# A change to a kernel

A Trainium2 kernel in Tile. Each change is traced through the code before it is run; then its result is given, and at the end why.

## The inputs

From the reference program:

~~~python
D_MODEL = 2048
BATCH = 1
SEQ = 256
DEPTH = 1
DEC_BATCH = 8
DEC_SEQ = 1
PAST_LEN = 256
PAGE_SIZE = 128
W_A = 2048
N_A_GROUPS = 8
A_GROUP = W_A // N_A_GROUPS
CHUNK = 128
W_B = 2048
N_B_BLOCKS = 16
B_BLOCK = W_B // N_B_BLOCKS
CONV_W = 4
C_RG = 8.0
N_HEADS = 16
HEAD_DIM = 128
N_KV = 4
N_IDX_HEADS = 16
IDX_DIM = 64
TOPK_MAX = 256
QBLOCK = 128
N_BRANCH = 3
EPS = 1e-6
SPLIT_SIZES = (W_A, W_A, W_A, W_B, W_B, N_HEADS * HEAD_DIM, N_KV * HEAD_DIM, N_KV * HEAD_DIM, N_IDX_HEADS * IDX_DIM, IDX_DIM, N_IDX_HEADS, N_HEADS * HEAD_DIM, N_BRANCH * D_MODEL)
N_IN = sum(SPLIT_SIZES)
kernel_name = 'hybrid_gmlp_rglru_dsa_decode_step'
_drawn_inputs = setup_inputs
def setup_inputs(seed: int = 0) -> dict:
    kit = iter(jax.random.split(jax.random.key(seed), 40))
    f32 = jnp.float32
    def nrm(shape, s=1.0):
        return jax.random.normal(next(kit), shape, f32) * s
    n_pages = PAST_LEN // PAGE_SIZE
    n_phys = (DEC_BATCH * n_pages * 5) // 4
    a_c = jax.random.uniform(next(kit), (DEPTH, W_B), f32, 0.9, 0.999)
    p = a_c ** (1.0 / C_RG)
    perm = jax.random.permutation(next(kit), n_phys)
    return {
        'x_prompt': nrm((BATCH, SEQ, D_MODEL)),
        'x_sample': nrm((DEC_BATCH, DEC_SEQ, D_MODEL)),
        'c_prompt': nrm((BATCH, D_MODEL)),
        'c_sample': nrm((DEC_BATCH, D_MODEL)),
        'cache_k': nrm((DEPTH, n_phys, PAGE_SIZE, N_KV, HEAD_DIM)),
        'cache_v': nrm((DEPTH, n_phys, PAGE_SIZE, N_KV, HEAD_DIM)),
        'cache_kidx': nrm((DEPTH, n_phys, PAGE_SIZE, IDX_DIM)),
        'state_conv': nrm((DEPTH, DEC_BATCH, CONV_W - 1, W_B)),
        'state_h': nrm((DEPTH, DEC_BATCH, W_B), 0.5),
        'page_table': perm[:DEC_BATCH * n_pages].reshape(DEC_BATCH, n_pages).astype(jnp.int32),
        'w_mod': nrm((DEPTH, D_MODEL, 3 * D_MODEL), 0.5 * D_MODEL ** -0.5),
        'b_mod': nrm((DEPTH, 3 * D_MODEL), 0.01),
        'g_pre': 1.0 + nrm((DEPTH, D_MODEL), 0.02),
        'w_in': nrm((DEPTH, D_MODEL, N_IN), D_MODEL ** -0.5),
        'g_v': 1.0 + nrm((DEPTH, W_A), 0.02),
        'w_s': nrm((DEPTH, N_A_GROUPS, CHUNK, CHUNK), CHUNK ** -0.5),
        'b_s': nrm((DEPTH, N_A_GROUPS, CHUNK), 0.01),
        'w_conv': nrm((DEPTH, CONV_W, W_B), CONV_W ** -0.5),
        'b_conv': nrm((DEPTH, W_B), 0.01),
        'w_rg_a': nrm((DEPTH, N_B_BLOCKS, B_BLOCK, B_BLOCK), B_BLOCK ** -0.5),
        'b_rg_a': nrm((DEPTH, W_B), 0.01),
        'w_rg_x': nrm((DEPTH, N_B_BLOCKS, B_BLOCK, B_BLOCK), B_BLOCK ** -0.5),
        'b_rg_x': nrm((DEPTH, W_B), 0.01),
        'lam': jnp.log(p) - jnp.log1p(-p),
        'w_pa': nrm((DEPTH, W_A, D_MODEL), W_A ** -0.5),
        'w_pb': nrm((DEPTH, W_B, D_MODEL), W_B ** -0.5),
        'w_pc': nrm((DEPTH, N_HEADS * HEAD_DIM, D_MODEL), (N_HEADS * HEAD_DIM) ** -0.5),
        'w_out': nrm((DEPTH, D_MODEL, D_MODEL), D_MODEL ** -0.5),
        'g_post': 1.0 + nrm((DEPTH, D_MODEL), 0.02),
    }
def setup_inputs(seed=0):
    import zlib
    import numpy as np
    out = dict(_drawn_inputs(seed))
    spreads = {}
    factors = {'g_pre': 2.709,
     'g_v': 7.583,
     'b_s': 8.0,
     'b_rg_a': 37.181,
     'b_rg_x': 26.454,
     'g_post': 23.345,
     'b_conv': 3.097}
    for name, (base, spread) in spreads.items():
        noise = np.random.default_rng([zlib.crc32(name.encode()), seed]).standard_normal(out[name].shape)
        drawn = base * np.exp(spread * noise) if base else spread * noise
        out[name] = jnp.asarray(drawn.astype(out[name].dtype))
    for name, factor in factors.items():
        out[name] = (out[name] * factor).astype(out[name].dtype)
    return out
~~~

## The kernel

This version passes the check below. Parts that the changes do not touch are left out, as marked.

~~~python
from collections import defaultdict
from contextlib import ExitStack
import concourse.bass as bass
import concourse.tile as tile
from concourse import mybir
from concourse._compat import with_exitstack
F32 = mybir.dt.float32
F32R = mybir.dt.float32r
I32 = mybir.dt.int32
AF = mybir.ActivationFunctionType
OP = mybir.AluOpType
PSUM = bass.MemoryType.PSUM
P = 128
D = 2048
KB = D // P
NP = 256
NS = 8
T = NP + NS
PAGES = 2
N_PHYS = 20
KEYS = 257
EPS = 1e-6
FILL = -3.0e38
TAKEN = -3.4e38
MASKED = -1.0e30
TOPK = 64
SCALE = 128.0 ** -0.5
U, VA, ZA, XB, ZB, Q, K, V, QI, KI, WI, ZC, GM = (
    0, 2048, 4096, 6144, 8192, 10240, 12288, 12800, 13312, 14336, 14400, 14416, 16464)
ORDER = [("ki", 0)]
ORDER += [("k", j) for j in range(4)] + [("v", j) for j in range(4)] + [("qi", j) for j in range(8)]
ORDER += [("va", j) for j in range(KB)] + [("q", j) for j in range(KB)] + [("zc", j) for j in range(KB)]
ORDER += [x for j in range(KB) for x in (("g2", j), ("pc", j))]
ORDER += [x for j in range(KB) for x in (("u", j), ("za", j))]
ORDER += [x for j in range(KB) for x in (("g0", j), ("pa", j))]
ORDER += [x for j in range(KB) for x in (("xb", j), ("zb", j), ("g1", j - 1)) if x[1] >= 0]
ORDER += [("g1", KB - 1)] + [("pb", j) for j in range(KB)] + [("out", j) for j in range(KB)]
EARLY = 32
PIECES = [(0, 1), (1, 1), (2, 2), (4, 4), (8, 4), (12, 4)]
FOLLOW = [[(0, 0, 1), (8, 0, 1), (16, 0, 1)],
          [(0, 1, 1), (24, 0, 2), (8, 1, 1), (28, 0, 2), (16, 1, 1)]]
FOLLOW += [[(j, k0, nk) for j in range(0, EARLY, 8 // nk)] for k0, nk in PIECES[2:]]
GATES = [(0, 8), (8, 8)]
NRAW = 6
AHEAD = 2
NEAR = 60
CUT = 2
MOD_BY = 22
BATCH = [1, 2, 2, 4, 4, 4, 4, 4]
def _mods():
    out, off = [], 0
    for width in [256 * nk for _, nk in PIECES] + [128 * nk for _, nk in GATES]:
        per = max(1, 1024 // width)
        out.append([])
        for k in range(0, KB, per):
            out[-1].append((width, list(range(k, k + per)), off))
            off += width * per * P
    return out
MODS = _mods()
def _stream():
    items, n = [("m", 0, i) for i in range(len(MODS[0]))], 0
    for q, units in enumerate(FOLLOW):
        ms = [("m", q + 1, i) for i in range(len(MODS[q + 1]))] if q + 1 < len(PIECES) else []
        done = 0
        for x, (j, k0, nk) in enumerate(units):
            while done < len(ms) and (x == 2 if q == 0 else done * MOD_BY * len(units) <= x * EARLY * len(ms)):
                items.append(ms[done])
                done += 1
            items.append(("w", n, [(t, k0, nk) for t in range(j, j + 8 // nk)]))
            n += 1
        assert done == len(ms)
    gate = [("m", q, i) for q in range(len(PIECES), len(MODS)) for i in range(len(MODS[q]))]
    units = 0
    for j in range(EARLY, len(ORDER)):
        for k0 in (0, 8):
            items.append(("w", n, [(j, k0, 8)]))
            n += 1
            if gate and ORDER[j][0] in ("u", "za", "g0", "pa"):
                if units % 16 in (2, 4, 6, 8):
                    items.append(gate.pop(0))
                units += 1
    assert not gate
    return items
STREAM = _stream()
C_GPRE, C_GV, C_GPOST, C_BMOD, C_BCONV, C_WCONV, C_BA, C_BX, C_LAM, C_SH, C_SC, C_END = (
    0, 16, 32, 48, 96, 112, 176, 192, 208, 224, 352, 736)
class Tasks:
    def __init__(self):
        self.at = defaultdict(list)
        self.now = 0
    def spawn(self, gen, delay=1):
        self.at[self.now + delay].append(gen)
    def run(self):
        for gen in self.at.pop(self.now, []):
            d = next(gen, None)
            if d is not None:
                self.at[self.now + d].append(gen)
        self.now += 1
    def drain(self):
        while self.at:
            self.run()
@with_exitstack
def trunk_kernel(ctx: ExitStack, tc: tile.TileContext, a: dict, o: dict):
    nc = tc.nc
    act, dve, pool, pe, sp = nc.scalar, nc.vector, nc.gpsimd, nc.tensor, nc.sync
    const = ctx.enter_context(tc.tile_pool(name="const", bufs=1))
    big = ctx.enter_context(tc.tile_pool(name="big", bufs=6))
    wpool = ctx.enter_context(tc.tile_pool(name="wpool", bufs=1))
    work = ctx.enter_context(tc.tile_pool(name="work", bufs=1))
    ps = ctx.enter_context(tc.tile_pool(name="ps", bufs=1, space=PSUM))
    phase = ExitStack()
    ctx.enter_context(tc.manual_schedule())
    def slot(name, dt=F32, shape=(P, KB, T)):
        return big.tile(list(shape), dt, name=name, tag="big")
    def w(name, n=T, dt=F32):
        return work.tile([P, n], dt, name=name, tag="w", bufs=12)
    def acc(name):
        return ps.tile([P, 512], F32, name=name, tag="acc", bufs=3)
    def pss(name):
        return ps.tile([P, 512], F32, name=name, tag="s", bufs=3)
    def pst(name):
        return ps.tile([P, 512], F32, name=name, tag="t", bufs=2)
    copy = lambda out, x, scale=1.0: act.activation(out, x, AF.Copy, scale=scale)
    mul = lambda out, x, y: dve.tensor_tensor(out, x, y, OP.mult)
    add = lambda out, x, y: dve.tensor_tensor(out, x, y, OP.add)
# ... lines 126 to 128 left out
    ct = const.tile([P, KB, 9], F32, name="ct")
    sp.dma_start(ct.rearrange("p k r -> p (k r)"), a["cT"])
    par = const.tile([P, C_END], F32, name="par")
    cpad = const.tile([P, KB, 32], F32, name="cpad")
    pool.memset(cpad, 0.0)
    ones = const.tile([P, P], F32, name="ones")
    dve.memset(ones, 1.0)
    warm = pst("warm")
    for _ in range(40):
        pe.matmul(warm[:, 0:P], ones, ones, start=True, stop=True)
    jp = w("jp", P, I32)
    pool.iota(jp, pattern=[[1, P]], base=0, channel_multiplier=-1)
    ident = const.tile([P, P], F32, name="ident")
    dve.tensor_scalar(ident, jp, 0.0, None, op0=OP.is_equal)
    def prm(c, k, n=1):
        return par[:, c + k:c + k + n]
    mA = const.tile([P, KB, 9], F32, name="mA")
    mB = const.tile([P, KB, 9], F32, name="mB")
    mG = const.tile([P, KB, 9], F32, name="mG")
    bsc1 = const.tile([P, KB], F32, name="bsc1")
    hb = const.tile([P, 2 * KB], F32, name="hb")
    sqacc = const.tile([P, T], F32, name="sqacc")
    vsr = const.tile([P, KB, NS], F32, name="vsr")
    rowc = const.tile([P, 16], F32, name="rowc")
    xs = const.tile([P, KB, NS], F32, name="xs")
# ... lines 154 to 160 left out
    cp = phase.enter_context(tc.tile_pool(name="attn", bufs=1))
    def ctile(name, shape, dt=F32, bufs=1):
        return cp.tile(list(shape), dt, name=name, tag=name, bufs=bufs)
# ... lines 164 to 170 left out
    rep = ctile("rep", [16, NS, 16])
    dve.tensor_copy(rep, ident[0:16, None, 0:16].to_broadcast([16, NS, 16]))
    blk = ctile("blk", [P, NS])
    dve.memset(blk, 1.0)
# ... lines 175 to 182 left out
    items = STREAM
    m0 = len(MODS[0])
    RAW = {}
    S = {}
    rawx = slot("rawx", shape=(P, 4, 8 * P))
    free = {"w": [wpool.tile([P, 8 * P], F32, name=f"raw{n}") for n in range(NRAW)],
            "m": [wpool.tile([P, 8 * P], F32, name=f"rawm{n}") for n in range(4)]}
    extra = [rawx[:, n, :] for n in range(4)]
    free["m"] += extra
    lent = max(i for i, it in enumerate(items) if it[0] == "m" and it[1] < len(PIECES))
    ahead = {x: [i for i, it in enumerate(items) if it[0] == x] for x in "wm"}
    resting, units = [], [0]
    def next_load(now):
        while resting and resting[0][0] < now:
            r = resting.pop(0)[1]
            if ahead["m"] and (ahead["m"][0] <= lent or not any(r is x for x in extra)):
                free["m"].append(r)
        if ahead["m"] and ahead["m"][0] > lent:
            free["m"] = [x for x in free["m"] if not any(x is y for y in extra)]
        return min((ahead[x][0] for x in "wm" if ahead[x] and free[x]), default=None)
    def load(i):
        it = items[i]
        ahead[it[0]].pop(0)
        r = RAW[i] = free[it[0]].pop(0)
        if it[0] == "m":
            width, ks, off = MODS[it[1]][it[2]]
            n = width * len(ks)
            sp.dma_start(r[:, :n], bass.AP(tensor=a["wmod"].tensor, offset=off, ap=[[n, P], [1, n]]))
        else:
            sp.dma_start(r, a["wall"][it[1]])
    def used(i):
        r = RAW.pop(i)
        if items[i][0] == "m":
            resting.append((units[0], r))
        else:
            free["w"].append(r)
        return r
    NEAR = 60
    SPLIT = {}
    n_split = [0]
    todo = []
    def split_plan(n=AHEAD):
        if ahead["w"] and ahead["w"][0] <= NEAR:
            n = min(n, 1)
        while len(SPLIT) <= n:
            i = n_split[0]
            if i < len(items) and items[i][0] == "m":
                n_split[0] += 1
                continue
            if i not in RAW:
                return
            n_split[0] += 1
            wh = wpool.tile([P, 8 * P], F32R, name="wh", tag="wh", bufs=AHEAD + 1)
            wl = wpool.tile([P, 8 * P], F32R, name="wl", tag="wl", bufs=AHEAD + 1)
            SPLIT[i] = (wh, wl)
            m = 8 * P // CUT
            todo.extend((i, wh, wl, slice(c, c + m)) for c in range(0, 8 * P, m))
    def split_high(n=0):
        i, wh, _, c = todo[n]
        copy(wh[:, c], RAW[i][:, c])
    def split_low():
        i, wh, wl, c = todo.pop(0)
        sub(wl[:, c], RAW[i][:, c], f32(wh[:, c]))
        if c.stop == 8 * P:
            used(i)
    def split_some(n=None):
        for _ in range(len(todo) if n is None else min(n, len(todo))):
            split_high()
            split_low()
    def rstd(out, x, more=None):
        n = out.shape[1]
        v, t = w("nv")[:, 0:n], w("nt")[:, 0:n]
        dve.tensor_scalar(v, x, 1.0 / D, EPS, op0=OP.mult, op1=OP.add)
        if more is not None:
            stt(v, more, 1.0 / D, v, OP.mult, OP.add)
        act.activation(out, v, AF.Sqrt)
        dve.reciprocal(out, out)
        mul(t, out, out)
        stt(t, t, -0.5, v, OP.mult, OP.mult)
        stt(out, t, 1.5, out, OP.add, OP.mult)
    def rstd_rows(sums):
        p = pss("rsP")
        for c, lo in enumerate((0, P, T - P)):
            for i, x in enumerate(sums):
                pe.matmul(p[:, c:c + 1], x[:, lo:lo + P], ones[:, 0:1], start=i == 0, stop=i == len(sums) - 1,
                          skip_group_check=True)
        r, dg = w("rr")[:, 0:3], w("dg")
        rstd(r, p[:, 0:3])
        dve.tensor_scalar(dg[:, 0:P], ident, r[:, 0:1], None, op0=OP.mult)
        dve.tensor_scalar(dg[:, P:NP], ident, r[:, 1:2], None, op0=OP.mult)
        dve.tensor_scalar(dg[:, NP:T], ident[:, P - NS:P], r[:, 2:3], None, op0=OP.mult)
        yield
        p = pss("rbP")
        pe.matmul(p[:, 0:T], ones, dg, start=True, stop=True)
        yield p[:, 0:T]
    xr = slot("xr")
    for i in range(4):
        sp.dma_start(xr[:, 4 * i:4 * i + 4, :], a["xT"][:, 4 * i:4 * i + 4, :])
    while (i := next_load(0)) is not None:
        load(i)
        if i == 1:
            sp.dma_start(par[:, 0:C_SH], a["par"][:, 0:C_SH])
    sp.dma_start(par[:, C_SH:C_END], a["par"][:, C_SH:C_END])
    sp.dma_start(pti, bass.AP(tensor=a["pt"].tensor, offset=0, ap=[[0, P], [1, 16]]))
    act.activation(w("warm")[:, 0:1], ones[:, 0:1], AF.Sqrt)
    sums = [sqacc, w("sqacc2")]
    for k in range(KB):
        s = w("xsq")
        act.activation(sums[k] if k < 2 else s, xr[:, k, :], AF.Square)
        if k > 1:
            add(sums[k % 2], sums[k % 2], s)
    def norm_x():
        add(sqacc, sums[0], sums[1])
        rows = rstd_rows([sqacc])
        next(rows)
        yield
        S["r"] = next(rows)
        yield
        copy(sqacc, S["r"])
        S["r"] = sqacc
    norm = norm_x()
    pool.tensor_copy(xs, xr[:, :, NP:T])
    dve.tensor_scalar(bsc1, prm(C_BMOD, KB, KB), 1.0, None, op0=OP.add)
    dve.tensor_scalar(hb, prm(C_BA, 0, 2 * KB), 0.5, None, op0=OP.mult)
    hh = slot("hh", F32R)
    hl = slot("hl", F32R)
    part = [slot("part0"), slot("part1")]
    tasks = Tasks()
    MOD = {}
    held = []
    done_h = set()
    def groups_of(q):
        width = MODS[q][0][0]
        groups = min(4, width // P)
        return groups, width // groups
    def mod_products(q, m, r):
        width, ks, _ = MODS[q][m]
        groups, n = groups_of(q)
        if m == 0:
            MOD[q] = pst("pmod")
        for x, k in enumerate(ks):
            for g in range(groups):
                c = x * width + g * n
                pe.matmul(MOD[q][32 * g:32 * g + 32, 0:n], cpad[:, k, :], r[:, c:c + n],
                          start=k == 0, stop=k == KB - 1, skip_group_check=True)
    def mod_item(i):
        _, q, m = items[i]
        held.append(i)
        if len(held) < BATCH[q]:
            return
        for x in held:
            mod_products(q, items[x][2], used(x))
        held.clear()
        if m == len(MODS[q]) - 1:
            if q == 0:
                piece = mod_piece(q)
                next(piece)
                next(norm)
                split_plan(0)
                split_high(0)
                for _ in piece:
                    pass
                for n in range(1, CUT):
                    split_high(n)
                for n in range(CUT):
                    split_low()
                next(norm, None)
            elif q < len(PIECES):
                tasks.spawn(mod_piece(q), 0)
                if q == len(PIECES) - 1:
                    tasks.spawn(gather_kix(), 0)
            else:
                tasks.spawn(mod_gate(q - len(PIECES)), 1)
    def mod_turn(q, ms):
        groups, n = groups_of(q)
        r = 32 * groups
        pt = pss("modT")
        for b in range(n // P):
            pe.transpose(pt[:, b * P:b * P + r], ms[0:r, b * P:(b + 1) * P], ident[0:r, 0:r])
        return pt[:, 0:n].rearrange("p (b g r) -> p b g r", b=n // P, g=4)
    def mod_rows(q):
        groups, n = groups_of(q)
        ms = w("ms")
        copy(ms[0:32 * groups, 0:n], MOD.pop(q)[0:32 * groups, 0:n])
        return ms
    def by_k(x, g):
        return x.rearrange("p (g b) r -> p b g r", g=g)
    def by_k1(x, g):
        b = x.shape[1] // g
        return x.rearrange("p (g b) -> p b g", g=g)[:, :, :, None].to_broadcast([P, b, g, 9])
    def mod_piece(q):
        k0, nk = PIECES[q]
        ms = mod_rows(q)
        yield 1
        pt = mod_turn(q, ms)
        ks = slice(k0, k0 + nk)
        g = groups_of(q)[0] // 2
        add(by_k(mB[:, ks, :], g), pt[:, :, 0:g, 0:9], by_k1(prm(C_BMOD, k0, nk), g))
        add(by_k(mA[:, ks, :], g), pt[:, :, g:2 * g, 0:9], by_k1(bsc1[:, ks], g))
        mul(mA[:, ks, :], mA[:, ks, :], prm(C_GPRE, k0, nk)[:, :, None].to_broadcast([P, nk, 9]))
        r = S["r"]
        ts, samples = {}, w("hsm")[:, 0:nk * NS].rearrange("p (k b) -> p k b", k=nk)
        for k in range(k0, k0 + nk + 1):
            if k < k0 + nk:
                t = ts[k] = w("h_")
                stt(t[:, 0:NP], xr[:, k, 0:NP], mA[:, k, 0:1], r[:, 0:NP], OP.mult, OP.mult)
                act.activation(hh[:, k, 0:NP], t[:, 0:NP], AF.Identity, bias=mB[:, k, 0:1])
                if k == k0:
                    mul(samples, xr[:, ks, NP:T], mA[:, ks, 1:9])
                    mul(samples, samples, r[:, None, NP:T].to_broadcast([P, nk, NS]))
                    add(samples, samples, mB[:, ks, 1:9])
                    copy(hh[:, ks, NP:T], samples)
            if k > k0:
                stt(hl[:, k - 1, 0:NP], ts[k - 1][:, 0:NP], mB[:, k - 1, 0:1], f32(hh[:, k - 1, 0:NP]), OP.add,
                    OP.subtract)
                if k == k0 + 1:
                    sub(hl[:, ks, NP:T], samples, f32(hh[:, ks, NP:T]))
                done_h.add(k - 1)
            yield 1
    def mod_gate(q):
        k0, nk = GATES[q]
        ms = mod_rows(len(PIECES) + q)
        yield 1
        pt = mod_turn(len(PIECES) + q, ms)
        ks = slice(k0, k0 + nk)
        add(by_k(mG[:, ks, :], 4), pt[:, :, :, 0:9], by_k1(prm(C_BMOD, 2 * KB + k0, nk), 4))
        mul(mG[:, ks, :], mG[:, ks, :], prm(C_GPOST, k0, nk)[:, :, None].to_broadcast([P, nk, 9]))
    def gather_kix():
        S["pages"] = nc.values_load_multi_w_load_instructions(
            pti[0:1, :], engines=[mybir.EngineType.SP], min_val=0, max_val=N_PHYS - 1,
            skip_runtime_bounds_check_because="a page table holds pages of the caches")[1]
        kix = S["kix"] = slot("kix", shape=(P, NS, KEYS))
        for i in range(NS * PAGES):
            b, g = divmod(i, PAGES)
            sp.dma_start(kix[:, b, g * P:(g + 1) * P], a["cidx"][bass.ds(S["pages"][i] * P, P), :])
            yield 1
    kT = ctile("kT", [P, 4, T])
# ... lines 420 to 431 left out
    def at(name, n=384, bufs=4):
        return cp.tile([P, n], F32, name=name, tag="at", bufs=bufs)
    def post_ki(j, src):
        copy(wiT, src[0:16])
        copy(kiT[64:P, :], src[64:P])
        sp.dma_start(kiT[0:64, :], kiT[64:P, :])
        act.dma_start(o["ki"], kiT[64:P, :])
# ... lines 439 to 441 left out
        for c in range(2):
            pe.transpose(p[:, c * 16:c * 16 + 16], wiT[:, c * P:(c + 1) * P], ident[0:16, 0:16])
        pe.matmul(p[:, 32:32 + NS], rep.rearrange("p b h -> p (b h)"), wiT[:, NP:T], start=True, stop=True,
                  skip_group_check=True)
        dve.tensor_scalar(wn.rearrange("p c h -> p (c h)"), p[:, 0:32], 1.0 / 32, None, op0=OP.mult)
        stt(wsel, p[:, 32:32 + NS], 1.0 / 32, blk, OP.mult, OP.mult)
        yield 2
        copy(kih, kiT[:, 0:NP])
        sub(kil, kiT[:, 0:NP], f32(kih))
        pool.tensor_copy(S["kix"][0:64, :, 256], kiT[0:64, NP:T])
    def post_k(j, src):
        copy(kT[:, j, :], src)
        if j == 3:
            act.dma_start(o["k"], kT)
        return
        yield
    def post_v(j, src):
        vt = w("vt")
        copy(vt, src)
        act.dma_start(o["v"][j], vt)
        yield 1
        p = pst("vP")
        for c in range(2):
            pe.transpose(p[:, c * P:(c + 1) * P], vt[:, c * P:(c + 1) * P], ident)
        pe.transpose(p[0:NS, 256:384], vt[:, NP:T], ident)
        dve.tensor_copy(vn[:, :, j * P:(j + 1) * P], p[:, 0:256].rearrange("p (c d) -> p c d", c=2))
        dve.tensor_copy(vs8[:, j * P:(j + 1) * P], p[0:NS, 256:384])
        if j == 3:
            yield 2
            p = pst("vsP")
            pe.matmul(p, sel.rearrange("b c r -> b (c r)"), vs8, start=True, stop=True)
            copy(vsb, p)
    def post_qi(j, src):
        qs = src[:, NP:T].rearrange("p (c s) -> p c s", c=4)
# ... lines 476 to 480 left out
        for e in range(2):
            h, g = slice(64 * e, 64 * e + 64), slice(64 - 64 * e, P - 64 * e)
            copy(qq[e][h], src[h, 0:NP])
            pool.tensor_tensor(qq[e][g], src[h, 0:NP], f32(qq[e][h]), OP.subtract)
        yield 2
        lg = [pss("lgP") for _ in range(2)]
        for e in range(2):
            for lo, hi in ((0, P), (P, NP)):
                for x in (kih, kil):
                    pe.matmul(lg[e][:, lo:lo + hi], qq[e][:, lo:hi], x[:, 0:hi], start=x is kih, stop=x is kil,
                              skip_group_check=True)
        for e in range(2):
            r = at("relu")
            act.activation(r, lg[e][:, 0:384], AF.Relu)
            hd = 2 * j + e
            for c, (lo, hi) in enumerate(((0, P), (P, 384))):
                if hd == 0:
                    dve.tensor_scalar(score[:, lo:hi], r[:, lo:hi], wn[:, c, 0:1], None, op0=OP.mult)
                else:
                    stt(score[:, lo:hi], r[:, lo:hi], wn[:, c, hd:hd + 1], score[:, lo:hi], OP.mult, OP.add)
        if j == 7:
            tasks.spawn(top_k(), 1)
    def causal(x, fill):
        pool.affine_select(x[:, 0:P], x[:, 0:P], [[-1, P]], OP.is_ge, fill, base=0, channel_multiplier=1)
        pool.affine_select(x[:, P:384], x[:, P:384], [[-1, NP]], OP.is_ge, fill, base=P, channel_multiplier=1)
    def top_k():
        causal(score, FILL)
        p = pss("slP")
        for s in range(2):
            for c in range(4):
                b = 2 * c + s
                pe.matmul(p[32 * c:32 * c + 32, 0:KEYS], qipad[:, c, 32 * s:32 * s + 32], S["kix"][:, b, :],
                          start=s == 0, stop=s == 1, skip_group_check=True)
        sr = at("srelu")
        act.activation(sr[:, 0:KEYS], p[:, 0:KEYS], AF.Relu)
        yield 1
        p = pst("ssP")
        pe.matmul(p[0:NS, 0:KEYS], wsel, sr[:, 0:KEYS], start=True, stop=True)
        copy(ss, p[0:NS, 0:KEYS])
        mx = [ctile(f"mx{i}", [P, 8]) for i in range(3)]
        for r in range(TOPK // 8):
# ... lines 522 to 526 left out
        causal(bias, MASKED)
        S["gkv"] = [slot(f"gkv{i}", shape=(P, NS, 2, 2, P)) for i in range(2)]
        tasks.spawn(gather(0), 1)
        yield 1
# ... lines 531 to 538 left out
        p = pst("brP")
        pe.matmul(p[:, 0:KEYS], sel.rearrange("b c r -> b (c r)"), ss, start=True, stop=True)
        copy(biasr, p[:, 0:KEYS])
    def post_va(j, src):
        if j == 0:
            S["vA"] = slot("vA", shape=(P, 2, D))
        g = w("ga")
        act.activation(g, src, AF.Gelu_apprx_tanh)
        s = w("gsq")
        act.activation(s, g, AF.Square)
        if j == 0:
            pool.tensor_copy(sqacc, s)
        else:
            pool.tensor_tensor(sqacc, sqacc, s, OP.add)
        pool.tensor_copy(vsr[:, j, :], g[:, NP:T])
        yield 2
        p = pst("vaP")
        for c in range(2):
            pe.transpose(p[:, c * P:(c + 1) * P], g[:, c * P:(c + 1) * P], ident)
        copy(S["vA"][:, :, j * P:(j + 1) * P], p[:, 0:256].rearrange("p (c d) -> p c d", c=2))
        if j == KB - 1:
            yield 56
            p = pst("vnP")
            for c in range(2):
                pe.matmul(p[:, c:c + 1], sqacc[:, c * P:(c + 1) * P], ones[:, 0:1], start=True, stop=True,
                          skip_group_check=True)
            pe.matmul(p[:, 2:2 + NS], ones, sqacc[:, NP:T], start=True, stop=True, skip_group_check=True)
            r = const.tile([P, 10], F32, name="vrs")
            rstd(r, p[:, 0:10])
# ... lines 568 to 574 left out
    def post_q(h, src):
# ... lines 576 to 578 left out
        qt = w("qt")
        copy(qt, src)
        qs = qt[:, NP:T].rearrange("p (c s) -> p c s", c=4)
        for s in range(2):
            dve.tensor_copy(qpad[n % 2][:, :, 36 * s + hh4], qs[:, :, s])
        if hh4 == 3:
            tasks.spawn(sample(n), 8 if n == 2 else 3)
        yield 1
        p = pss("sP")
        pe.matmul(p[:, 0:P], qt[:, 0:P], kT[:, n, 0:P], start=True, stop=True, skip_group_check=True)
        pe.matmul(p[:, P:384], qt[:, P:NP], kT[:, n, 0:NP], start=True, stop=True, skip_group_check=True)
# ... lines 590 to 618 left out
    def gather(pair):
        for i in range(NS * PAGES):
            half, page = divmod(i, NS)
            sp.dma_start(S["gkv"][half][:, page].rearrange("p w n x -> p (w n x)"),
                         a["ckv"][pair, bass.ds(S["pages"][i] * P, P), :])
            if i % 2:
                yield 1
# ... lines 626 to 671 left out
    def hi_lo(j, x, scale=1.0, pair=None):
        ah, al = pair or (S["ah"], S["al"])
        copy(ah[:, j, :], x, scale)
        if scale == 1.0:
            sub(al[:, j, :], x, f32(ah[:, j, :]))
        else:
            stt(al[:, j, :], x, scale, f32(ah[:, j, :]), OP.mult, OP.subtract)
    def operands(j):
        if j == 0:
            S["ah"] = slot("ah", F32R)
            S["al"] = slot("al", F32R)
    def silu2(src):
        t = w("tz")
        act.activation(t, src, AF.Tanh, scale=0.5)
        d = w("dz")
        stt(d, t, 1.0, src, OP.add, OP.mult)
        return d
    def post_zc(j, src):
        d = silu2(src)
        if j < 8:
            yield 8 - j
        operands(j)
        x = w("xc_")
        stt(x, S["oc"][:, j, :], 0.5, d, OP.mult, OP.mult)
        hi_lo(j, x)
    G = {}
    def post_g(j, src):
        t = G[j] = w("tg")
        act.activation(t, src, AF.Tanh, scale=0.5)
        return
        yield
    def post_pc(j, src):
        if j == 0:
            S["mg"] = slot("mg")
        stt(S["mg"][:, j, :], G.pop(j), 1.0, src, OP.add, OP.mult)
        return
        yield
    def post_pa(j, src):
        x = w("gp")
        stt(x, G.pop(j), 1.0, src, OP.add, OP.mult)
        pool.tensor_tensor(S["mg"][:, j, :], S["mg"][:, j, :], x, OP.add)
        return
        yield
    def post_g1(j, src):
        act.activation(S["tg"][:, j, :], src, AF.Tanh, scale=0.5)
        return
        yield
    def post_pb(j, src):
        if j == 0:
            S["mh"] = slot("mh", F32R)
            S["ml"] = slot("ml", F32R)
        x = w("gp")
        stt(x, S["tg"][:, j, :], 1.0, src, OP.add, OP.mult)
        add(x, x, S["mg"][:, j, :])
        hi_lo(j, x, 0.5, (S["mh"], S["ml"]))
        return
        yield
    def post_u(j, src):
# ... lines 730 to 732 left out
        act.activation(gu, src, AF.Gelu_apprx_tanh)
        p = pss("spP")
        for c in range(2):
            pe.matmul(p[:, c * P:(c + 1) * P], S["vA"][:, c, j * P:(j + 1) * P], S["wsT"][:, g, :], start=True,
                      stop=True, skip_group_check=True)
        yield 1
        x = w("sp")
# ... lines 740 to 744 left out
    def post_za(j, src):
        d = silu2(src)
        x = G.pop(j)
        stt(x, x, 0.5, d, OP.mult, OP.mult)
        hi_lo(j, x)
        return
        yield
    def post_xb(j, src):
        operands(j)
        xp = S["xp"][j % 3]
        copy(xp[:, 3:3 + T], src)
        xc = w("xc")
        taps = [prm(C_WCONV, i * KB + j) for i in range(4)]
# ... lines 758 to 764 left out
        wgh, wgl, xch, xcl = S["gate"]
        copy(wgh, S["wrg"][:, :, j, :])
        pool.tensor_tensor(wgl, S["wrg"][:, :, j, :], f32(wgh), OP.subtract)
        copy(xch, xc)
        pool.tensor_tensor(xcl, xc, f32(xch), OP.subtract)
        yield 1
        p = [pss("gaP"), pss("giP")]
        for i in range(2):
            for n, (x, y) in enumerate(((wgh, xch), (wgh, xcl), (wgl, xch))):
# ... lines 774 to 795 left out
        x = w("hx")
        stt(x, h, 0.5, G.pop(j), OP.mult, OP.mult)
        hi_lo(j, x)
        if j == KB - 1:
            sp.dma_start(o["conv"], S["convo"])
            sp.dma_start(o["h"], S["hout"])
    def post_zb(j, src):
        G[j] = silu2(src)
        return
        yield
    def post_out(j, src):
        if j == 0:
            S["o"] = slot("o")
            S["x"] = slot("x", shape=(P, 2, D))
            sp.dma_start(S["x"], a["xp"].rearrange("(c p) d -> p c d", c=2))
            act.activation(w("warm")[:, 0:1], ones[:, 0:1], AF.Sqrt)
        s = sqacc if j == 0 else w("osq")
        act.activation(s, src, AF.Square)
        if 0 < j < KB - 1:
# ... lines 815 to 820 left out
    POST = dict(ki=post_ki, k=post_k, v=post_v, qi=post_qi, va=post_va, q=post_q, zc=post_zc, g2=post_g, pc=post_pc,
                u=post_u, za=post_za, g0=post_g, pa=post_pa, xb=post_xb, zb=post_zb, g1=post_g1, pb=post_pb,
                out=post_out)
    def start_a():
        phase.close()
        ab = phase.enter_context(tc.tile_pool(name="branches", bufs=1))
        S["wsT"] = ab.tile([P, 8, P], F32, name="wsT")
        S["bsb"] = ab.tile([P, 8, P], F32, name="bsb")
# ... lines 829 to 833 left out
        S["tg"] = ab.tile([P, KB, T], F32, name="tg")
        S["xp"] = [ab.tile([P, 3 + T], F32, name=f"xp{i}") for i in range(3)]
        for x in S["xp"]:
            pool.memset(x[:, 0:3], 0.0)
        S["gate"] = [ab.tile([P, 2, P], F32R, name=f"wg{i}") for i in range(2)]
        S["gate"] += [ab.tile([P, T], F32R, name=f"xcs{i}") for i in range(2)]
        S["convo"] = ab.tile([P, KB, 27], F32, name="convo")
        S["hout"] = ab.tile([P, KB, 9], F32, name="hout")
        S["cl"] = ab.tile([P, KB], F32, name="cl")
        log_sigmoid(ab, S["cl"], prm(C_LAM, 0, KB))
        pool.tensor_copy(S["convo"][:, :, 3:19].rearrange("p k (j b) -> p k j b", j=2), st[:, :, 1:3, :])
        cs = S["cs"] = ab.tile([P, KB, NS], F32, name="cs")
        ct_ = ab.tile([P, KB, NS], F32, name="ct_")
        for i in range(3):
            x = ct_ if i else cs
            taps = prm(C_WCONV, i * KB, KB)[:, :, None].to_broadcast([P, KB, NS])
            pool.tensor_tensor(x, st[:, :, i, :], taps, OP.mult)
            y = x if i else prm(C_BCONV, 0, KB)[:, :, None].to_broadcast([P, KB, NS])
            pool.tensor_tensor(cs, cs, y, OP.add)
    def log_sigmoid(ab, out, x):
        t = [ab.tile([P, KB], F32, name=f"ls{i}") for i in range(4)]
        dve.tensor_scalar(t[0], x, -1.0, None, op0=OP.mult)
        dve.tensor_tensor(t[0], t[0], x, OP.min)
        act.activation(t[0], t[0], AF.Exp)
        dve.tensor_scalar(t[1], t[0], 2.0, None, op0=OP.add)
        dve.reciprocal(t[1], t[1])
        mul(t[0], t[0], t[1])
        mul(t[1], t[0], t[0])
        last = 19
        dve.tensor_scalar(t[2], t[1], 1.0 / last, 1.0 / (last - 2), op0=OP.mult, op1=OP.add)
        for d in range(last - 4, 0, -2):
            mul(t[2], t[2], t[1])
            dve.tensor_scalar(t[2], t[2], 1.0 / d, None, op0=OP.add)
        mul(t[2], t[2], t[0])
        dve.tensor_scalar(t[3], x, 0.0, 4.0, op0=OP.min, op1=OP.mult)
        stt(out, t[2], -8.0, t[3], OP.mult, OP.add)
    def start_b():
        S["wrg"] = slot("wrg", shape=(P, 2, KB, P))
        sp.dma_start(S["wrg"], a["wrg"])
    BEFORE = {("pc", 8): start_a, ("pa", 2): start_b}
    RHS = dict(pc="a", pa="a", pb="a", out="m")
    ACC = {}
    def product(j, k0, nk, wh, wl):
        kind, f = ORDER[j]
        if k0 == 0 and (kind, f) in BEFORE:
            BEFORE[kind, f]()
        early = j < EARLY
        last = k0 + nk == KB
        if early or k0 == 0:
            ACC[j] = pss("acc") if early and not last and j % 4 == 3 else acc("acc")
        c = ACC[j]
        xh, xl = {None: (hh, hl), "a": (S.get("ah"), S.get("al")), "m": (S.get("mh"), S.get("ml"))}[RHS.get(kind)]
        assert RHS.get(kind) or done_h.issuperset(range(k0, k0 + nk))
        for kk in range(nk):
            k = k0 + kk
            for n, (x, y) in enumerate(((wh, xh), (wh, xl), (wl, xh))):
                pe.matmul(c[:, 0:T], x[:, kk * P:(kk + 1) * P], y[:, k, :],
                          start=n == 0 and (kk == 0 if early else k == 0),
                          stop=n == 2 and (kk == nk - 1 if early else k == KB - 1))
        if early:
            pj = part[j // KB][:, j % KB, :]
            if k0 == 0:
                (copy if j % 2 else dve.tensor_copy)(pj, c[:, 0:T])
            elif not last:
                add(pj, c[:, 0:T], pj)
            else:
                x = w("sum")
                add(x, c[:, 0:T], pj)
                tasks.spawn(POST[kind](f, x), 1)
        elif last:
            tasks.spawn(POST[kind](f, c[:, 0:T]), 1)
        tasks.run()
    for i, it in enumerate(items):
        while (x := next_load(units[0])) is not None:
            load(x)
        if i == 1:
            next(norm)
        late = it[0] == 'w' and ORDER[it[2][0][0]][0] == "zb"
        pieces = len(it[2]) if it[0] == "w" else 0
        if i >= m0 and not late:
            split_plan()
            split_some(CUT // 2 if pieces > 2 else None)
        if it[0] == "m":
            mod_item(i)
            continue
        units[0] += 1
        wh, wl = SPLIT.pop(i)
        col = 0
        for j, k0, nk in it[2]:
            product(j, k0, nk, wh[:, col:col + nk * P], wl[:, col:col + nk * P])
            col += nk * P
            if col == 4 * P:
                split_some()
        if late:
            split_plan(AHEAD - 1)
            split_some()
    tasks.drain()
    banks = {}
    def turn(c, g):
        p = banks[c, g] = (acc if len(banks) < 3 else pss if len(banks) < 5 else pst)("oT")
        for i in range(4):
            pe.transpose(p[:, i * P:(i + 1) * P], S["o"][:, 4 * g + i, c * P:(c + 1) * P], ident)
    def sums_of(p, x):
        for c in range(2):
            pe.matmul(p[:, c:c + 1], x[:, c * P:(c + 1) * P], ones[:, 0:1], start=True, stop=True,
                      skip_group_check=True)
        pe.matmul(p[:, 2:10], ones, x[:, NP:T], start=True, stop=True, skip_group_check=True)
    p = pss("rsP")
    r = w("rr")[:, 0:10]
    turn(0, 0)
# ... lines 944 to 947 left out
    for c, g in order[1:]:
        turn(c, g)
    yt = slot("yt", shape=(P, 2, 512))
    for c, g in order:
        if (c, g) == (0, 3):
# ... lines 953 to 957 left out
        if (c, g) in ((1, 0), (1, 2)):
            t = yt[:, g // 2, :]
            act.activation(t, banks[c, g], AF.Copy, scale=r[:, c:c + 1])
            pool.tensor_tensor(y, y, t, OP.add)
        else:
            stt(y, banks[c, g], r[:, c:c + 1], y, OP.mult, OP.add)
        sp.dma_start(o["yp"][c * P:(c + 1) * P, g * 512:(g + 1) * 512], y)
    phase.close()
def _layout(i):
# ... lines 967 to 971 left out
    tiles = {}
    for n, (kind, j) in enumerate(ORDER):
        if kind == "ki":
# ... lines 975 to 977 left out
            t[:, :, 64:P] = v[:, :, KI:KI + 64]
        else:
            m, c = (i[mats[kind]][0], j * P) if kind in mats else (w_in, cols[kind] + j * P)
            t = m[:, c:c + P].reshape(KB, P, P)
        tiles[n] = t
    for kind, n, blocks in STREAM:
        if kind == "w":
            at = 0
            for j, k0, nk in blocks:
                wall[n, :, at:at + nk] = tiles[j][k0:k0 + nk].transpose(1, 0, 2)
                at += nk
    wm = i["w_mod"][0].reshape(KB, P, 3, D)
    cols_of = [np.concatenate([wm[:, :, t, k0 * P:(k0 + nk) * P] for t in (0, 1)], 2) for k0, nk in PIECES]
    cols_of += [wm[:, :, 2, k0 * P:(k0 + nk) * P] for k0, nk in GATES]
    wmod = np.concatenate([np.concatenate([v[k] for k in ks], 1).reshape(-1)
                           for v, loads in zip(cols_of, MODS) for _, ks, _ in loads])[None]
    def feat(x):
        return np.moveaxis(x.reshape(x.shape[:-1] + (KB, P)), -1, 0)
    x = np.concatenate([i["x_prompt"][0], i["x_sample"][:, 0]], 0)
    c = np.concatenate([i["c_prompt"], i["c_sample"]], 0)
# ... lines 998 to 1002 left out
    ins = dict(
        wall=wall.reshape(-1, P, 8 * P), wmod=wmod, par=par,
        xp=i["x_prompt"][0], xT=feat(x).transpose(0, 2, 1), cT=feat(c).transpose(0, 2, 1).reshape(P, -1),
        pt=i["page_table"].reshape(1, -1),
        ckv=np.stack([i["cache_k"][0].transpose(0, 3, 2, 1), i["cache_v"][0]], 2).reshape(
            -1, P, 2, 2, 2 * P).transpose(3, 0, 1, 2, 4).reshape(2, -1, 4 * P),
# ... lines 1009 to 1013 left out
OUTS = dict(yp=(NP, D), ys=(P, KB, NS), k=(P, 4, T), v=(4, P, T), ki=(64, T), conv=(P, KB, 27), h=(P, KB, 9), gv=(P, KB, NS))
def _build(nc, ins):
    a = {n: nc.dram_tensor(f"in_{n}", v.shape, mybir.dt.from_np(v.dtype), kind="ExternalInput").ap()
         for n, v in ins.items()}
    o = {n: nc.dram_tensor(f"out_{n}", s, F32, kind="ExternalOutput").ap() for n, s in OUTS.items()}
    with tile.TileContext(nc) as tc:
        trunk_kernel(tc, a, o)
def _results(r):
    import numpy as np
    yp, ys, k, v, ki, conv, h, gv = (np.asarray(r[f"out_{n}"]) for n in OUTS)
    def rows(x):
        return np.ascontiguousarray(x.transpose(2, 1, 0).reshape(x.shape[2], -1))
    kt = k.transpose(2, 1, 0)
    vt = v.transpose(2, 0, 1)
    kit = ki.T
    cv = conv.transpose(2, 1, 0).reshape(27, D)
    hr = rows(h)
    c = np.ascontiguousarray
    return (c(yp[None]), c(rows(ys)[:, None]), c(kt[None, None, :NP]), c(vt[None, None, :NP]), c(kit[None, None, :NP]),
            c(cv[None, None, 0:3]), c(hr[None, 0:1]), c(kt[None, NP:, None]), c(vt[None, NP:, None]),
            c(kit[None, NP:, None]), c(cv[3:].reshape(1, 3, NS, D).transpose(0, 2, 1, 3)), c(hr[None, 1:]),
            c(rows(gv)[None, :, None]))
def kernel(**inputs):
    import numpy as np
    import concourse.bacc as bacc
    from concourse.bass_utils import run_bass_kernel_spmd
    ins = _layout({n: np.asarray(v) for n, v in inputs.items()})
    nc = bacc.Bacc("TRN2", target_bir_lowering=False, num_devices=1, dynamic_dma_scratch_size=1024)
    _build(nc, ins)
    r = run_bass_kernel_spmd(nc, [{f"in_{n}": v for n, v in ins.items()}], core_ids=[0])
    return _results(r.results[0])
~~~

## The check

Each version is built for the chip and then run in the instruction-level simulator with its race detector on. The run must end, and the outputs must be finite and agree with the reference within bounds. A version can fail by a data race, a semaphore race, a deadlock, NaN or inf, wrong values, a read of memory that it has not written, or a refusal by the build. The simulator fills memory that was never written with NaN and refuses most reads of bytes that still belong to an earlier tile. Tile gives a tile its slot at its first write; tiles of one tag take their slots in the order in which the code first writes them, while other ready work may be reordered; a deadlock over slots is found when the kernel is built.

## Change 1, to the kernel above

~~~diff
--- before.py
+++ after.py
@@ -38,14 +38,14 @@
 EARLY = 32
 PIECES = [(0, 1), (1, 1), (2, 2), (4, 4), (8, 4), (12, 4)]
 FOLLOW = [[(0, 0, 1), (8, 0, 1), (16, 0, 1)],
-          [(0, 1, 1), (24, 0, 2), (8, 1, 1), (28, 0, 2), (16, 1, 1)]]
+          [(0, 1, 1), (8, 1, 1), (24, 0, 2), (16, 1, 1), (28, 0, 2)]]
 FOLLOW += [[(j, k0, nk) for j in range(0, EARLY, 8 // nk)] for k0, nk in PIECES[2:]]
 GATES = [(0, 8), (8, 8)]
+VISITS = [(2, 2), (0, 1, 3, 4), (0, 1, 3, 5), (0, 3, 6, 9), (0, 3, 6, 9)]
 NRAW = 6
 AHEAD = 2
 NEAR = 60
 CUT = 2
-MOD_BY = 22
 BATCH = [1, 2, 2, 4, 4, 4, 4, 4]
 def _mods():
     out, off = [], 0
@@ -63,7 +63,7 @@
         ms = [("m", q + 1, i) for i in range(len(MODS[q + 1]))] if q + 1 < len(PIECES) else []
         done = 0
         for x, (j, k0, nk) in enumerate(units):
-            while done < len(ms) and (x == 2 if q == 0 else done * MOD_BY * len(units) <= x * EARLY * len(ms)):
+            while done < len(ms) and x >= VISITS[q][done // BATCH[q + 1]]:
                 items.append(ms[done])
                 done += 1
             items.append(("w", n, [(t, k0, nk) for t in range(j, j + 8 // nk)]))
@@ -280,7 +280,7 @@
         sp.dma_start(xr[:, 4 * i:4 * i + 4, :], a["xT"][:, 4 * i:4 * i + 4, :])
     while (i := next_load(0)) is not None:
         load(i)
-        if i == 1:
+        if i == m0 - 1:
             sp.dma_start(par[:, 0:C_SH], a["par"][:, 0:C_SH])
     sp.dma_start(par[:, C_SH:C_END], a["par"][:, C_SH:C_END])
     sp.dma_start(pti, bass.AP(tensor=a["pt"].tensor, offset=0, ap=[[0, P], [1, 16]]))
@@ -301,6 +301,7 @@
         copy(sqacc, S["r"])
         S["r"] = sqacc
     norm = norm_x()
+    next(norm)
     pool.tensor_copy(xs, xr[:, :, NP:T])
     dve.tensor_scalar(bsc1, prm(C_BMOD, KB, KB), 1.0, None, op0=OP.add)
     dve.tensor_scalar(hb, prm(C_BA, 0, 2 * KB), 0.5, None, op0=OP.mult)
@@ -311,17 +312,15 @@
     MOD = {}
     held = []
     done_h = set()
-    def groups_of(q):
-        width = MODS[q][0][0]
-        groups = min(4, width // P)
-        return groups, width // groups
+    def group_of(q):
+        return MODS[q][0][0] // 4
     def mod_products(q, m, r):
         width, ks, _ = MODS[q][m]
-        groups, n = groups_of(q)
+        n = group_of(q)
         if m == 0:
             MOD[q] = pst("pmod")
         for x, k in enumerate(ks):
-            for g in range(groups):
+            for g in range(4):
                 c = x * width + g * n
                 pe.matmul(MOD[q][32 * g:32 * g + 32, 0:n], cpad[:, k, :], r[:, c:c + n],
                           start=k == 0, stop=k == KB - 1, skip_group_check=True)
@@ -354,16 +353,21 @@
             else:
                 tasks.spawn(mod_gate(q - len(PIECES)), 1)
     def mod_turn(q, ms):
-        groups, n = groups_of(q)
-        r = 32 * groups
+        n = group_of(q)
         pt = pss("modT")
+        if n < P:
+            for g in range(4):
+                f, r = slice(n * (g % 2), n * (g % 2) + n), slice(32 * g, 32 * g + 32)
+                pe.matmul(pt[f, 32 * (g // 2):32 * (g // 2) + 32], ms[r, 0:n], ident[r, r], start=True, stop=True,
+                          skip_group_check=True)
+            return pt[:, 0:64].rearrange("p (b g r) -> p b g r", b=1, g=2)
         for b in range(n // P):
-            pe.transpose(pt[:, b * P:b * P + r], ms[0:r, b * P:(b + 1) * P], ident[0:r, 0:r])
+            pe.transpose(pt[:, b * P:b * P + P], ms[:, b * P:(b + 1) * P], ident)
         return pt[:, 0:n].rearrange("p (b g r) -> p b g r", b=n // P, g=4)
     def mod_rows(q):
-        groups, n = groups_of(q)
+        n = group_of(q)
         ms = w("ms")
-        copy(ms[0:32 * groups, 0:n], MOD.pop(q)[0:32 * groups, 0:n])
+        copy(ms[:, 0:n], MOD.pop(q)[:, 0:n])
         return ms
     def by_k(x, g):
         return x.rearrange("p (g b) r -> p b g r", g=g)
@@ -376,7 +380,7 @@
         yield 1
         pt = mod_turn(q, ms)
         ks = slice(k0, k0 + nk)
-        g = groups_of(q)[0] // 2
+        g = pt.shape[2] // 2
         add(by_k(mB[:, ks, :], g), pt[:, :, 0:g, 0:9], by_k1(prm(C_BMOD, k0, nk), g))
         add(by_k(mA[:, ks, :], g), pt[:, :, g:2 * g, 0:9], by_k1(bsc1[:, ks], g))
         mul(mA[:, ks, :], mA[:, ks, :], prm(C_GPRE, k0, nk)[:, :, None].to_broadcast([P, nk, 9]))
@@ -392,6 +396,8 @@
                     mul(samples, samples, r[:, None, NP:T].to_broadcast([P, nk, NS]))
                     add(samples, samples, mB[:, ks, 1:9])
                     copy(hh[:, ks, NP:T], samples)
+            if nk == 4 and q == 3 and k > k0:
+                yield 1
             if k > k0:
                 stt(hl[:, k - 1, 0:NP], ts[k - 1][:, 0:NP], mB[:, k - 1, 0:1], f32(hh[:, k - 1, 0:NP]), OP.add,
                     OP.subtract)
@@ -880,7 +886,7 @@
         early = j < EARLY
         last = k0 + nk == KB
         if early or k0 == 0:
-            ACC[j] = pss("acc") if early and not last and j % 4 == 3 else acc("acc")
+            ACC[j] = pss("acc") if early and not last and j % 2 else acc("acc")
         c = ACC[j]
         xh, xl = {None: (hh, hl), "a": (S.get("ah"), S.get("al")), "m": (S.get("mh"), S.get("ml"))}[RHS.get(kind)]
         assert RHS.get(kind) or done_h.issuperset(range(k0, k0 + nk))
@@ -893,7 +899,7 @@
         if early:
             pj = part[j // KB][:, j % KB, :]
             if k0 == 0:
-                (copy if j % 2 else dve.tensor_copy)(pj, c[:, 0:T])
+                (copy if j % 2 or nk > 1 else dve.tensor_copy)(pj, c[:, 0:T])
             elif not last:
                 add(pj, c[:, 0:T], pj)
             else:
@@ -906,8 +912,6 @@
     for i, it in enumerate(items):
         while (x := next_load(units[0])) is not None:
             load(x)
-        if i == 1:
-            next(norm)
         late = it[0] == 'w' and ORDER[it[2][0][0]][0] == "zb"
         pieces = len(it[2]) if it[0] == "w" else 0
         if i >= m0 and not late:
~~~

### Trace

1. The hunks, in order.
- `FOLLOW[1]`: the five units are reordered; the stream order and the `wall` layout follow `STREAM`.
- `VISITS` replaces `MOD_BY`: it sets where the "m" loads stand in the stream, and so the use of the `free["m"]` buffers.
- `i == m0 - 1`: the first `par` DMA moves.
- `next(norm)` moves ahead of the main loop: tags "s" (`rsP`) and "w".
- `group_of`: always 4 groups. For q = 0, 1 (width 256), n goes from 128 to 64; `MOD[q]` has tag "t".
- `mod_turn`: a new `n < P` branch of four matmuls into one `pss("modT")` tile.
- `mod_rows`: copies all 128 partitions.
- `g = pt.shape[2] // 2`; one more `yield 1` for q = 3.
- `ACC[j]`: tag "s" for odd j; the choice of copy engine changes.

2. `VISITS` indexing. The widths are 256, 256, 512, 1024, 1024, 1024, so the loads per piece are 4, 4, 8, 16, 16, 16.
- q=0: 4 loads, `BATCH[1]`=2, indices 0 and 1, both x ≥ 2. There are 3 units, so all four are placed.
- q=1: 8 loads, batch 2, thresholds 0, 1, 3, 4, with 5 units.
- q=2: 16 loads, batch 4, thresholds 0, 1, 3, 5, with 8 units.
- q=3 and q=4: thresholds up to 9, with 16 units.
- q=5: `ms` is empty, so `VISITS[5]` is never evaluated.

`assert done == len(ms)` holds. A batch of 4 needs four buffers, and `free["m"]` starts with 8.

3. Is `done_h` ready in time? `tasks.run()` ticks once per `product`. A piece adds k0 on its third tick and one more k per tick after that.
- Piece 0 runs inline.
- Piece 1 is spawned before unit (16,0,1), which gives 8 ticks before (0,1,1) needs k=1.
- Piece 2 is spawned before x=4, unit (28,0,2), which gives 4 ticks: k=2 on tick 3 and k=3 on tick 4. The next product needs {2,3}, so the assert is met exactly.
- Piece 3 is spawned before x=5 and has 3 units × 4 = 12 ticks. With the extra yield, k=4,5,6,7 are added on ticks 4, 6, 8, 10.
- Pieces 4 and 5 have 7 units × 2 = 14 ticks and need 6.

The assert passes on every piece.

4. `par` and `norm`. m0 = 4, and item 3 is loaded in the first `while`, because eight "m" buffers are free. The DMA is therefore traced before `bsc1` reads `prm(C_BMOD, KB, KB)`. The first `next(norm)` reads `sums[0]` and `sums[1]`, both written in the Square loop just above. It writes `rsP` and then `dg`. The two later `next(norm)` calls in `mod_item` are unchanged. `dg` stays live in tag "w" (12 slots) until `rbP`, with only `ms` allocated between, so no slot is short.

5. `mod_products` at q=0, n=64. Group g writes `MOD[0][32g:32g+32, 0:64]` from `r[:, x*256 + 64g : +64]`. Both operands start at partition 0 and span 128 rows. The four outputs are four column tiles, one per quadrant. `start=k == 0` clears only that group's quadrant, so the accumulation over 16 k is independent per group. `mod_rows` then reads `[:, 0:64]` on 128 partitions, all of which were written.

6. Values of the new turn. Groups 0 and 1 hold shift features 0–63 and 64–127; groups 2 and 3 hold the scale features.
- g=0: `pt[0:64, 0:32]` from `ms[0:32, 0:64]`, `ident[0:32, 0:32]`.
- g=1: `pt[64:128, 0:32]` from partitions 32–63.
- g=2: `pt[0:64, 32:64]` from partitions 64–95.
- g=3: `pt[64:128, 32:64]` from partitions 96–127.

Each is `ms[r].T @ I`, a [64, 32] block. The view has b=1, g=2, r=32, so `pt.shape[2] // 2` = 1. `mB` takes columns 0:9 and `mA` takes columns 32:41. All of `pt[:, 0:64]` is written. The start of g=2 clears written-bits in quadrants 0–1 but not g=0's data, and nothing accumulates afterwards. For q ≥ 2, n is 128 or 256 with four groups as before, and g = 2. The arithmetic is right.

7. Are the operands legal? The Trainium skill, "TensorE: Matmul & The Clock Gate", says the row position comes from where `lhsT` and `rhs` start and the column position from where the output starts, at 0/32/64/96. The positions here are (0,0), (32,64), (64,0), (96,64). Both operands share their start partition, so this rule is met. Whether the builder takes a 32-row by 64-column tile at row 96, the Trainium skill does not say; a refusal there remains possible and is not shown by any printed line.

8. Neighbours on TensorE. The four matmuls are consecutive, and no data dependency links them: they read `ms` and `ident` and write disjoint bytes. They are four different row tiles, and all write the single `pss("modT")` tile, one 2 KiB bank. g=0 (rows 0–31) and g=2 (rows 64–95) both write quadrants 0–1. g=1 (rows 32–63) and g=3 (rows 96–127) both write quadrants 2–3.

Does anything keep g=0 and g=2 apart? The TensorE page cited above says matmuls in distinct row groups run concurrently, starting a few ns apart. The Trainium skill, "PSUM — Partial Sum Buffer", says different row tiles may not use one bank at the same time, and that two such writes into one bank × quadrant raise the collision error at 4 or more fp32 columns; these write 32. Tile gives two TensorE instructions on one bank queue order only, which does not separate row tiles. Each row tile would need its own PSUM tile, and here `pt` is shared. `skip_group_check=True` adds no wait.

The old code ran one transpose from partition 0 at this point, so the hazard is new. It is met in piece 0, before the first `product`, and again in piece 1. This is an unordered PSUM bank conflict.

9. Tag "s" pressure. Odd j now take `pss("acc")` while `early and not last`. Each such tile is read by the copy or add in the same `product`. `modT` is read by the two adds in the same step that writes it, and `S["r"]` is moved to `sqacc` before any product. No tile waits on a later tile of its tag, so three slots form no cycle. The copy on ScalarE for `nk > 1` reads PSUM and writes SBUF, which is legal.

10. Extra yield at q=3. `ts[k-1]` and `samples` in tag "w" live a few ticks longer. Non-last early products allocate no "w" tile, so the piece holds `ms`, `hsm` and four `h_`, well under 12. The left-out parts (post_ki, top_k, sample and others) are not judged; the diff does not touch them.

11. Weighing. Stream bookkeeping, values and slot counts close. The one fault the printed lines show is in step 8: matmuls from different row tiles into the same bank and quadrants with no wait between them, on every schedule. A build refusal of the tile shape or of row 96 would come earlier but is not established. The forecast is a data race on the `modT` bank.

Verdict before the run: it fails with a data race (chance of passing: 25 in 100).

### Result

The version failed with a data race.

~~~text
PsumBankConflict: PSUM bank conflict (core 0): PE WRITE(modT_353) and the earlier PE WRITE(modT_353) both use PSUM bank 3, partitions 0-31, and nothing orders them: the earlier instruction is PE instruction #109 and engine PE is only synchronized with PE instructions through #107. PSUM collision: two Tensor Engine matmuls from different row tiles (stationary operands at SBUF partitions 0 and 64, tiling mode 32x64) write the same PSUM bank quadrant (partitions 0-63 and 0-63) without ordering. The PE array runs different row tiles of one tiling mode concurrently; on trn2 this is NRT error 1004 (PSUM_COLLISION) at 4 or more fp32 columns per matmul and silently wrong sums at 1-2 columns.
Prior Instruction I-354 :  PE Matmult wait:S[Activation_49]>=20 out=[dt.float32@modT_353_set:[[512, 64], [1, 32]]] in=[dt.float32@ident_122_set:[[128, 32], [1, 32]], dt.float32@ms_346_set:[[264, 32], [1, 64]]] start_tensor_calc=True stop_tensor_calc=True tile_size=(32, 64) tile_position=(0, 0) 
Current Instruction I-356 :  PE Matmult out=[dt.float32@modT_353_set+32:[[512, 64], [1, 32]]] in=[dt.float32@ident_122_set+8256:[[128, 32], [1, 32]], dt.float32@ms_346_set+16896:[[264, 32], [1, 64]]] start_tensor_calc=True stop_tensor_calc=True tile_size=(32, 64) tile_position=(64, 0) 
~~~

## Trying a fix

Step 8 found this: I-354 is g=0 at row tile 0 and I-356 is g=2 at row 64, both 32x64 writes of `modT_353`, partitions 0-63, bank 3. A repair must give all four matmuls one row tile; contracting over all 128 partitions does so without another bank.

~~~diff
--- before.py
+++ after.py
@@ -359,5 +359,5 @@
             for g in range(4):
                 f, r = slice(n * (g % 2), n * (g % 2) + n), slice(32 * g, 32 * g + 32)
-                pe.matmul(pt[f, 32 * (g // 2):32 * (g // 2) + 32], ms[r, 0:n], ident[r, r], start=True, stop=True,
+                pe.matmul(pt[f, 32 * (g // 2):32 * (g // 2) + 32], ms[:, 0:n], ident[:, r], start=True, stop=True,
                           skip_group_check=True)
             return pt[:, 0:64].rearrange("p (b g r) -> p b g r", b=1, g=2)
~~~

Every matmul now spans rows 0-127, so queue order suffices, and `ident[:, r]` still selects rows 32g to 32g+31. The 96 unselected rows add zero: `ident[:, r]` is zero there, and the values it multiplies are finite, since `mod_rows` writes all 128 partitions and the `cpad` padding is zero. The outputs stay at partitions 0 and 64, with no new tile. The main remaining risk is a later fault hidden by the early stop; the traced counts favour passing. Chance of passing: 84 in 100.

The patched version passed the check.

The patch cures the fault, as the passing run confirms in the simulator; the patched version was not run on a chip. It gives up only the overlap of the 32-row tiles. The cause's "must give all four matmuls one row tile" is too strong: g=0 and g=1 in one bank and g=2 and g=3 in another would also keep row tiles off a shared bank quadrant.

## Why change 1 failed

The rule is in the Trainium skill, "PSUM — Partial Sum Buffer": TensorE writes from different row tiles of one tiling mode may not meet unordered in one bank × quadrant, even at disjoint columns, and queue order does not part them. A chip is exposed too (not run). Before the change, the transposes into `modT` all started at partition 0, so they shared one row tile.

The trace in hindsight. Step 8 decided it, and it names the pair that the message reports. Step 7's doubt about the build is settled: the failing version was built and ran as far as these matmuls, so the 32-row by 64-column tiles were accepted, row 96 included.

Step 8's "Each row tile would need its own PSUM tile" is too strong in the same way: row tiles that write different quadrants of one bank, as g=0 and g=1 do, do not meet in a bank × quadrant. Step 4's slot count for `dg` and step 8's account of the old code hold. Between the writes of `dg` and its read by the `rbP` matmul, the only tile of tag "w" first written is `ms`. For q = 0, 1 the old code had n = 128 and ran one transpose from partition 0.

The patched version ran to the end, so the `done_h` assert that step 3 finds met exactly did hold, and no second fault lay behind the first.

The verdict rested on no left-out line. `cpad` is zeroed in a printed line, but the lines that fill its first columns, and `stt` and `sub`, are unprinted and were assumed.

To carry over. When a change slices matmul operands at different start partitions, list each matmul's row position and the bank and quadrants it writes. Two row tiles of one tiling mode that write one bank × quadrant with nothing ordering them can collide even on disjoint columns, and TensorE queue order does not separate them.
